# A change to a kernel

A Trainium2 kernel in Tile. Each change is traced through the code before it is run; then its result is given, and at the end why.

## The inputs

From the reference program:

~~~python
D_MODEL = 2048
BATCH = 1
SEQ = 256
DEPTH = 1
A_HEAD_DIM = 128
A_WIDTH = D_MODEL // 2
A_HEADS = A_WIDTH // A_HEAD_DIM
A_CHUNK = 64
B_HEAD_DIM = 128
B_WIDTH = D_MODEL // 2
B_HEADS = B_WIDTH // B_HEAD_DIM
Q_BLOCK = 128
D_FF = -(-(8 * D_MODEL) // (3 * 256)) * 256
N_IN = 4 * A_WIDTH + 3 * B_WIDTH + B_HEADS + 2 * D_MODEL
RMS_EPS = 1e-6
CHUNK = 64
N_META = 16
D_RWKV = 1024
RWKV_HEAD = 64
N_RWKV_HEADS = D_RWKV // RWKV_HEAD
D_DECAY_LORA = 64
D_AAA_LORA = 64
D_CONV = 1024
CONV_GROUP = 64
CONV_WIDTH = 3
LNX_EPS = 64e-5
RW_COLS = 4 * D_RWKV + D_DECAY_LORA + D_AAA_LORA
CV_COLS = 4 * D_CONV
IN_COLS = RW_COLS + CV_COLS
D_MIX = D_RWKV + D_CONV
_drawn_inputs = setup_inputs
def setup_inputs(seed=0):
    out = dict(first_inputs(seed))
    for name, value in second_inputs(seed + 1).items():
        if name != "x":
            out[name + "_2"] = value
    return out
def setup_inputs(seed=0):
    import zlib
    import numpy as np
    out = dict(_drawn_inputs(seed))
    spreads = {}
    factors = {'hgrn_norm_w': 4.455,
     'norm_mix_post': 2.983,
     'norm_ffn_pre': 3.057,
     'norm_ffn_post': 13.102,
     'w_lora_up_2': 5.448,
     'a0_2': 7.629,
     'k_k_2': 200.0,
     'k_a_2': 5.451,
     'lnx_g_2': 19.465,
     'lnx_b_2': 200.0,
     'b_fox_f': 5.033}
    for name, (base, spread) in spreads.items():
        noise = np.random.default_rng([zlib.crc32(name.encode()), seed]).standard_normal(out[name].shape)
        drawn = base * np.exp(spread * noise) if base else spread * noise
        out[name] = __import__('jax').numpy.asarray(drawn.astype(out[name].dtype))
    for name, factor in factors.items():
        out[name] = (out[name] * factor).astype(out[name].dtype)
    return out
~~~

## The kernel

This version passes the check below. Parts that the changes do not touch are left out, as marked.

~~~python
import math
from contextlib import ExitStack
import concourse.bass as bass
import concourse.tile as tile
from concourse import mybir
from concourse._compat import with_exitstack
from concourse.masks import make_identity
F32 = mybir.dt.float32
F32R = mybir.dt.float32r
U8 = mybir.dt.uint8
AF = mybir.ActivationFunctionType
ALU = mybir.AluOpType
AX = mybir.AxisListType
P = 128
D = 2048
S = 256
NM = 16
L = S + NM
KT = D // P
DFF = 5632
NH = 8
RMS_EPS = 1e-6
LNX_EPS = 64e-5
NEG = -1.0e30
WCH = 1024
EMH = math.exp(-0.5)
RATE2 = 1.2
def bc(ap, n):
    return ap.unsqueeze(len(ap.shape)).to_broadcast(list(ap.shape) + [n])
def bc_mid(ap, n):
    s = list(ap.shape)
    return ap.unsqueeze(1).to_broadcast([s[0], n] + s[1:])
# ... lines 33 to 41 left out
):
    nc = tc.nc
    pe, act, dve, pool = nc.tensor, nc.scalar, nc.vector, nc.gpsimd
    PSUM = bass.MemoryType.PSUM
    const = ctx.enter_context(tc.tile_pool(name="const", bufs=1))
    wpool = ctx.enter_context(tc.tile_pool(name="wpool", bufs=4))
    apool = ctx.enter_context(tc.tile_pool(name="apool", bufs=1))
    ps_acc = ctx.enter_context(tc.tile_pool(name="ps_acc", bufs=6, space=PSUM))
    ps_mix = ctx.enter_context(tc.tile_pool(name="ps_mix", bufs=2, space=PSUM))
    dram = ctx.enter_context(tc.tile_pool(name="dram", bufs=1, space=bass.MemoryType.DRAM))
    def acc_bank():
        b = ps_acc.tile([P, 512], F32, name="acc")
        return b
    def mix_bank():
        b = ps_mix.tile([P, 512], F32, name="mx")
        return b
    queue = []
    credit = [0.0]
    def step():
        while queue:
            try:
                return next(queue[0]) or 1.0
            except StopIteration:
                queue.pop(0)
        return 0.0
    def pump(n):
        credit[0] = min(credit[0] + n, n)
        with ExitStack() as es:
            if behind[0] is not None:
                for ins in splits[-1 - behind[0]]:
                    es.enter_context(tc.issue_after(ins.ins))
            while queue and credit[0] > 0.0:
                credit[0] -= step()
    def drain():
        while queue:
            step()
# ... lines 78 to 80 left out
    def split(hi, lo, src):
        return (
            act.copy(hi, src),
            dve.tensor_tensor(lo, src, hi.bitcast(F32), ALU.subtract),
        )
    AHEAD = 3
# ... lines 87 to 95 left out
    def plan_super(w2, c0, ncol, kts, ch=2):
        for k in range(0, len(kts), ch):
            plan.append((w2, kts[k], min(ch, len(kts) - k), c0, ncol))
    def plan_cols(w2, c0, ncol, kts, width=512, ch=2):
        for c in range(c0, c0 + ncol, width):
            plan_super(w2, c, min(width, c0 + ncol - c), kts, ch)
    def load_chunk():
# ... lines 103 to 109 left out
        st = wpool.tile([P, WCH], F32, name="st", bufs=3)
# ... lines 111 to 116 left out
    def issue_chunk():
# ... lines 118 to 120 left out
        if len(how) == 2:
            make, home = how
            src = make(st)
            if home is None:
                wh, wl = (wpool.tile([P, WCH], F32R, name=name) for name in ("wh", "wl"))
# ... lines 126 to 138 left out
        else:
            wh, wl = (wpool.tile([P, WCH], F32R, name=name)[:, :st.shape[1]] for name in ("wh", "wl"))
        with ExitStack() as es:
            hold.extend(hold_at.pop(len(splits), ()))
            while hold:
                es.enter_context(tc.issue_after(hold.pop().ins))
            splits.append(split(wh, wl, st))
        ready.append(tuple(w.rearrange("p (k n) -> p k n", n=ncol) for w in (wh, wl)))
    def next_chunk(k0, c0, ncol):
        _, pk, nk, pc, pn = plan[pos[1]]
        assert (pk, pc, pn) == (k0, c0, ncol), (plan[pos[1]], k0, c0, ncol)
        pos[1] += 1
        while len(splits) < min(len(plan), pos[1] + AHEAD):
            issue_chunk()
        return nk, ready.pop(0)
    def ahead(n):
        while len(splits) < min(len(plan), pos[1] + n):
            issue_chunk()
    def take():
        pos[1] += 1
        ahead(0)
        return ready.pop(0)
    def feat_super(c0, ncol, nkt, hilo, n, evac):
# ... lines 162 to 164 left out
        while k0 < nkt:
            nk, (wh, wl) = next_chunk(k0, c0, ncol)
            ops = [hilo(k0 + k) for k in range(nk)]
            for i, ((m, mw), a) in enumerate(zip(groups, accs)):
                wide = 2 * n <= 512
                av = a[:mw, :2 * n].rearrange("p (a t) -> p a t", a=2) if wide else a[:mw, :n]
                for k in range(nk):
# ... lines 172 to 174 left out
                    if wide:
                        pe.matmul(av, wh[:, k, m:m + mw], pair, start=first, stop=False)
                        mm_last[0] = pe.matmul(
                            av[:, 1, :], wl[:, k, m:m + mw], pair[:, 0, :], start=False, stop=last
                        )
                    else:
                        pe.matmul(av, wh[:, k, m:m + mw], pair[:, 0, :], start=first, stop=False)
                        pe.matmul(av, wh[:, k, m:m + mw], pair[:, 1, :], start=False, stop=False)
                        mm_last[0] = pe.matmul(av, wl[:, k, m:m + mw], pair[:, 0, :], start=False, stop=last)
                if k0 + nk == nkt:
                    evac(i, av)
            k0 += nk
            pump(rate[0])
    def total(dst, ps):
        act.copy(dst, ps[:, 1, :])
        return dve.tensor_tensor(dst, ps[:, 0, :], dst, ALU.add)
    def scaled(dst, ps, row):
        total(dst, ps)
        dve.tensor_tensor(dst, dst, row, ALU.mult)
    def tok_super(c0, kts, hilo, evac, ncol=512, head=0, tail=0, hook=None, early=False):
        width = min(ncol, 512)
        ch = 1024 // ncol if ncol > 512 else 2
# ... lines 197 to 201 left out
        def run(key, ci):
# ... lines 203 to 207 left out
            for k in range(nk):
                j = ci * ch + k
                hi, lo = (hilo(kts[j], tb)[:, i, tb * P:(tb + 1) * P] for i in range(2))
                wk, wm = (w[:, k, h * width:(h + 1) * width] for w in (wh, wl))
                pe.matmul(a, hi, wk, start=j == 0, stop=False)
                pe.matmul(a, lo, wk, start=False, stop=False)
                mm_last[0] = pe.matmul(a, hi, wm, start=False, stop=j == nkt - 1)
        for key in keys:
            for ci in range(head):
# ... lines 217 to 232 left out
    FC = 344
    OUT1_KT = list(range(8, 12)) + list(range(4)) + list(range(12, KT))
    OUT2_KT = list(range(4, 8))
    ALL_KT = list(range(KT))
# ... lines 237 to 246 left out
    SEVEN = range(1, 8)
    PAIRS = ((0, 1), (2, 3))
    PLAIN = list(range(4, KT))
    seven_home = [0]
    def plan_seven(c):
        w = w_ffn_in[0].rearrange("(k p) (h n) -> p k h n", p=P, h=2)
        box = {}
        def blocks(dst, k):
            nc.sync.dma_start(dst.rearrange("p (h n) -> p h n", n=512), w[:, k, :, c:c + 512])
        def load_st(k):
            st = wpool.tile([P, WCH], F32, name="st", bufs=3)
            blocks(st, k)
            return st
        def load_pair(p):
            if p == 0:
                box["x"], box["r"] = T(0), T(1)
            k0, k1 = PAIRS[p]
            blocks(box["r"][:, p * WCH:(p + 1) * WCH], k1)
            return load_st(k0)
        def xs(i, n=1):
            return box["x"][:, i * 512:(i + n) * 512]
        def rs(p, h):
            return box["r"][:, p * WCH + h * 512:p * WCH + h * 512 + 512]
        def make_e1(p, st):
            b11, b12 = st[:, :512], st[:, 512:]
            dve.tensor_tensor(xs(3 * p), b12, b11, ALU.subtract)
            dve.tensor_tensor(b12, rs(p, 1), b12, ALU.subtract)
            return st
        def make_e2(p, _):
            dve.tensor_tensor(xs(1 + p), rs(p, 1), xs(3 * p), ALU.subtract)
            return xs(2 * p, 2)
        def make_lt(_):
            r = box["r"].rearrange("p (q h n) -> p q h n", q=2, h=2)[:, :, 0, :]
            x = xs(1, 2).rearrange("p (q n) -> p q n", q=2)
            dve.tensor_tensor(x, r, x, ALU.subtract)
            return xs(1, 2)
        def add(load, make):
            plan.append((load, make, (None, None, None, None, 2, 8)[seven_home[0] % 6]))
            seven_home[0] += 1
        def plain(k):
            add(lambda: load_st(k), lambda st: st)
# ... lines 288 to 313 left out
    ident = const.tile([P, P], F32)
    make_identity(nc, ident)
    ones = const.tile([P, P], F32)
    dve.memset(ones, 1.0)
    eps_t = const.tile([P, 2], F32)
# ... lines 319 to 321 left out
    kpool = ctx.enter_context(tc.tile_pool(name="kpool", bufs=1, side="right"))
    mixers = ExitStack()
    cb1 = mixers.enter_context(tc.tile_pool(name="cb1", bufs=1, side="right"))
    tpool = mixers.enter_context(tc.tile_pool(name="tpool", bufs=1, side="right"))
    def T(i, dt=F32):
        t = tpool.tile([P, 2048], dt, name=f"t{i}")
        return t
    def T8(i, dt=F32):
        return T(i, dt).rearrange("p (k t) -> p k t", t=S)
    def T4(i):
        return T(i, F32R).rearrange("p (k a t) -> p k a t", a=2, t=S)
    scr_stack = ExitStack()
    scr = scr_stack.enter_context(tc.tile_pool(name="scr", bufs=2, side="right"))
    x2d = x[0]
    prow = scr.tile([P, 2, P], F32, name="prow", tag="qe1", bufs=1)
    pcol = const.tile([P, 2, P], F32)
# ... lines 338 to 340 left out
    def add_rows(key, ap, g):
        n = ap.shape[0]
        nc.gpsimd.dma_start(prow[fill[g]:fill[g] + n, g, :], ap)
        rows[key] = (g, fill[g])
        fill[g] += n
    def r128(ap):
        return ap.rearrange("(n p) -> n p", p=P)
    def pv(key, i, n=1):
        g, o = rows[key]
        return pcol[:, g, o + i:o + i + n]
    def param_cols(g):
        b = mix_bank()
        pe.transpose(b[:, :P], prow[:, g, :], ident)
        dve.tensor_copy(pcol[:, g, :], b[:, :P])
    xt = [T(i) for i in (6, 7)]
    def load_x(c0, n):
        for tb in range(2):
            cs = slice(c0, c0 + n)
            nc.sync.dma_start(xt[tb][:, cs], x2d[tb * P:(tb + 1) * P, cs])
    pre_row = scr.tile([16, P], F32, name="pre_row", tag="qe0", bufs=1)
# ... lines 361 to 372 left out
    pre_col = cb1.tile([P, 16], F32)
# ... lines 374 to 376 left out
    def operand(n=S):
        t = apool.tile([P, KT, 2, n], F32R, name="opnd")
        return t
    def split_pair(t, src):
        return split(t[:, :, 0, :], t[:, :, 1, :], src)
    ah = operand()
    def x_pair(kp):
        b = mix_bank()
        for j in range(2):
            for tb in range(2):
                k = 2 * kp + j
                pe.transpose(
                    b[:, j * S + tb * P:j * S + (tb + 1) * P], xt[tb][:, k * P:(k + 1) * P], ident
                )
        bv = b.rearrange("p (k t) -> p k t", t=S)
        h = scr.tile([P, 2, S], F32, name="hq", tag="lg")
        dve.tensor_tensor(h, bv, bc(pre_col[:, 2 * kp:2 * kp + 2], S), ALU.mult)
        hold[:] = split_pair(ah[:, 2 * kp:2 * kp + 2], h)
# ... lines 395 to 399 left out
    def h_ops0(k):
        while x_pairs[0] < min(KT // 2, k // 2 + 3):
            x_pair(x_pairs[0])
            x_pairs[0] += 1
        return h_ops(k)
    def h_ops(k):
        return ah[:, k]
    def h_tok(k, tb):
        return ah[:, k]
    ssq = cb1.tile([P, 2], F32)
    rst = cb1.tile([P, 2], F32)
    rr1 = cb1.tile([P, S], F32, name="rr1")
    dg = cb1.tile([P, S], F32)
    dg_last = [None]
    def inv_norm(dst, src):
        q = act.activation(dst, src, AF.Sqrt, scale=1.0 / D, bias=eps_r)
        dve.reciprocal(dst, dst)
        return q
    def spread(r2):
        dg_last[0] = dve.tensor_tensor(
            dg.rearrange("p (b t) -> p b t", t=P), bc_mid(ident, 2), bc(r2, P), ALU.mult
        )
        b = mix_bank()
        pe.matmul(b[:, :S], ones, dg, start=True, stop=True)
        return b[:, :S]
    def token_sums(b, parts):
        for tb in range(2):
            for i, t in enumerate(parts):
                pe.matmul(
                    b[:, tb:tb + 1], t[:, tb * P:(tb + 1) * P], ones[:, 0:1],
                    start=i == 0, stop=i == len(parts) - 1,
                )
    def row_scales():
        xsq = T(2)
        for tb in range(2):
            act.activation(xsq, xt[tb], AF.Square, accum_out=ssq[:, tb:tb + 1])
            yield
        inv_norm(rst, ssq)
        for _ in range(2):
            yield
        act.copy(rr1, spread(rst))
# ... lines 441 to 444 left out
    bfox = cb1.tile([P, NH], F32)
# ... lines 446 to 454 left out
    cmask = cb1.tile([P, P], F32)
# ... lines 456 to 460 left out
    up_f = const.tile([P, P], F32)
# ... lines 462 to 466 left out
    LEVELS = [16, 8, 4, 2, 1]
    lmask = cb1.tile([P, len(LEVELS), P], U8)
    def block_upper(lev):
        nb = P // lev
        bd = scr.tile([P, P], F32, name="bd", tag="z")
# ... lines 472 to 483 left out
    def level_masks():
        prev = block_upper(32)
        for li, lev in enumerate(LEVELS):
            bd = block_upper(lev)
            mt = scr.tile([P, P], F32, name="mt", tag="pt")
# ... lines 489 to 498 left out
    e127 = cb1.tile([P, P], F32)
    pool.memset(e127, 0.0)
    pool.memset(e127[:, P - 1:P], 1.0)
    lbt = cb1.tile([P, 5, NH], F32)
    omu = const.tile([P, 33], F32)
    oka = const.tile([P, 8], F32)
# ... lines 505 to 520 left out
    def feat_section(c0, evac):
        for s in range(2):
            feat_super(c0 + 512 * s, 512, KT, h_ops0, S, lambda i, ps, s=s: evac(4 * s + i, ps))
# ... lines 524 to 528 left out
    fz = cb1.tile([P, 5, 2, NH], F32)
    def ev_bv(s, tb, ps):
        n = min(FC, 1024 - FC * s)
        act.activation(bv[:, tb, FC * s:FC * s + n], ps[:, :n], AF.Copy, scale=rst[:, tb:tb + 1])
        if n < FC:
            act.activation(fz[:, 0, tb, :], ps[:, n:], AF.Copy, scale=rst[:, tb:tb + 1])
# ... lines 535 to 541 left out
    def pipeline(stages, n):
        for t in range(n + len(stages) - 1):
            for i in reversed(range(len(stages))):
                if 0 <= t - i < n:
                    stages[i](t - i)
                    yield
    exp_last = [None]
    def fox():
# ... lines 550 to 557 left out
        for tb in range(2):
            pe.transpose(b[:NH, tb * P:(tb + 1) * P], fz[:, 4, tb, :], ident)
        fc = scr.tile([NH, 2, S], F32, name="fc", tag="qe0", bufs=1)
        dve.memset(fc[:, 0, :], 1.0)
        dve.tensor_tensor_scan(fc[:, 1, :], fc[:, 0, :], b[:NH, :S], 0.0, ALU.mult, ALU.add)
        fc_dram = dram.tile([NH, S], F32, name="fc_dram")
# ... lines 564 to 568 left out
        def scores(hd):
            b = banks[hd] = mix_bank()
            pe.matmul(b[:, 0:P], bq[:, hd, 0:P], bk[:, hd, 0:P], start=True, stop=True)
            pe.matmul(b[:, P:3 * P], bq[:, hd, P:S], bk[:, hd, :], start=True, stop=True)
        def maxima(hd):
            b = banks.pop(hd)
            lg = lgs[hd] = scr.tile([P, 3 * P], F32, name="lg", tag="lg")
# ... lines 576 to 579 left out
            st8 = sts[hd] = scr.tile([P, 8], F32, name="st8")
# ... lines 581 to 587 left out
        def normalise(hd):
            lg, st8 = lgs[hd], sts.pop(hd)
            dve.reciprocal(st8[:, 6:8], st8[:, 4:6])
            dve.tensor_scalar(lg[:, 0:P], lg[:, 0:P], st8[:, 6:7], None, ALU.mult)
            dve.tensor_scalar(lg[:, P:], lg[:, P:], st8[:, 7:8], None, ALU.mult)
        def turn(hd):
            lg = lgs.pop(hd)
            b = mix_bank()
            for j in range(3):
                pe.transpose(b[:, j * P:(j + 1) * P], lg[:, j * P:(j + 1) * P], ident)
            pt = pts[hd] = scr.tile([P, 3 * P], F32, name="pt", tag="pt")
            act.copy(pt, b[:, :3 * P])
        def values(hd):
            pt = pts.pop(hd)
            b = mix_bank()
            pe.matmul(b[:, :S], bv[:, 0, hd * P:(hd + 1) * P], pt[:, 0:S], start=True, stop=False)
            pe.matmul(b[:, P:S], bv[:, 1, hd * P:(hd + 1) * P], pt[:, S:], start=False, stop=True)
            act.copy(ob[:, hd, :], b[:, :S])
        yield from pipeline([scores, maxima, normalise, turn, values], NH)
# ... lines 607 to 609 left out
    def ev_af(j, ps):
        sgn = scr.tile([P, S], F32, name="sgn", tag="pt")
        z = scr.tile([P, S], F32, name="z")
        scaled(z, ps, rr1)
        act.activation(ka[:, j, :], z, AF.Sigmoid, scale=-1.0)
        act.activation(sgn, z, AF.Sigmoid)
        pool.tensor_scalar(ka[:, j, :], ka[:, j, :], lbt[:, 4, j:j + 1], None, ALU.mult)
        pool.tensor_scalar(ba[:, j, :], sgn, lbt[:, 4, j:j + 1], lbt[:, 3, j:j + 1], ALU.mult, ALU.add)
    feat_section(1024, ev_af)
    def log_decay():
        for j in range(0, NH, 2):
            with tc.issue_after(exp_last[0].ins):
                act.activation(ba[:, j:j + 2, :], ba[:, j:j + 2, :], AF.Ln)
            yield
            for i in range(4):
                sl = ba[:, j + i // 2, (i % 2) * P:(i % 2 + 1) * P]
                dve.tensor_tensor_scan(sl, ones, sl, 0.0, ALU.mult, ALU.add)
# ... lines 627 to 632 left out
    def hgrn():
        qes = [scr.tile([P, 4, S], F32, name=f"qe{i}", bufs=1) for i in range(2)]
        kes = [scr.tile([P, 4, S], F32, name=f"ke{i}", bufs=1) for i in range(2)]
# ... lines 636 to 641 left out
        for g in range(2):
            hs = slice(4 * g, 4 * g + 4)
            bsc = None
            for lev in [128, 64, 32] + LEVELS:
                qe, ke = qes[par], kes[par]
                par ^= 1
                def v(t):
                    return t.rearrange("p h (n m) -> p (h n) m", m=2 * lev)
# ... lines 650 to 667 left out
                if lev == 128:
                    b = mix_bank()
                    for h in range(4):
                        pe.matmul(b[:, h * P:(h + 1) * P], ke[:, h, 0:P], qe[:, h, P:S], start=True, stop=True)
                    act.copy(scx, b.rearrange("p (h n) -> p h n", n=P))
                    yield
                    continue
                if lev >= 32:
                    for tb in range(2):
                        b = mix_bank()
                        b4 = b.rearrange("p (h n) -> p h n", n=P)
                        for n0 in range(0, P, 2 * lev):
                            r = slice(n0, n0 + lev)
                            c = slice(n0 + lev - 1, n0 + 2 * lev)
                            for h in range(4):
                                pe.matmul(
                                    b4[r, h, c], ke[:, h, tb * P + n0:tb * P + n0 + lev],
                                    qe[:, h, tb * P + c.start:tb * P + c.stop], start=True, stop=True,
                                )
                            act.copy(scs[r, tb, :, c], b4[r, :, c])
# ... lines 688 to 690 left out
                for tb in range(2):
# ... lines 692 to 694 left out
                    def asking(t):
                        return t.rearrange("p (n m) -> p n m", m=2 * lev)[:, :, lev - 1:]
                    for h in range(4):
                        for i in range(0, P, 64):
                            ks = slice(tb * P + i, tb * P + i + 64)
                            pe.matmul(
                                asking(b4[i:i + 64, h, i:i + 64]), ke[:, h, ks], asking(qe[:, h, ks]),
                                start=True, stop=True,
                            )
                    def all_asking(t):
                        return t.rearrange("p h (n m) -> p h n m", m=2 * lev)[:, :, :, lev - 1:]
# ... lines 706 to 711 left out
            dk = scr.tile([P, 2, 4], F32, name="dk")
# ... lines 713 to 715 left out
            b = mix_bank()
            pe.matmul(b[:, :8], e127, dk.rearrange("p b h -> p (b h)"), start=True, stop=True)
            dve.tensor_tensor(
                scs[:, :, :, P - 1], scs[:, :, :, P - 1], b[:, :8].rearrange("p (b h) -> p b h", h=4), ALU.add
            )
            yield
            for tb in range(2):
                b = mix_bank()
                for h in range(4):
# ... lines 725 to 727 left out
                    if tb == 1:
                        pe.matmul(o_, scx[:, h, :], va[:, 0, dsl], start=True, stop=False)
                    pe.matmul(o_, scs[:, tb, h, :], va[:, tb, dsl], start=tb == 0, stop=True)
                st8 = scr.tile([P, 12], F32, name="hst")
                on = scr.tile([P, 4, P], F32, name="on", tag="lg")
# ... lines 733 to 755 left out
    def ev_ag(j, ps):
        z = scr.tile([P, S], F32, name="z")
        scaled(z, ps, rr1)
        act.activation(ga_s[:, j, :], z, AF.Sigmoid)
        pool.tensor_tensor(ga_s[:, j, :], ga_s[:, j, :], z, ALU.mult)
    feat_section(3072, ev_ag)
    def cols(s, n=512):
        return slice(n * s, n * s + n)
# ... lines 764 to 770 left out
    def pre_b():
        up["b"] = [T4(3), T4(5)]
        for q in range(4):
            ks = slice(2 * q, 2 * q + 2)
            split_pair(up["b"][q // 2][:, 2 * (q % 2):2 * (q % 2) + 2], ob[:, ks, :])
            yield
            g = gb_t[q // 2][:, cols(q % 2, 1024)]
            with tc.issue_after(hgrn_last[0].ins):
                act.activation(g, g, AF.Sigmoid)
            yield
# ... lines 781 to 783 left out
    def ev_ga(s, tb, ps):
        with tc.issue_after(hgrn_last[0].ins):
            act.activation(ga_t[tb][:, cols(s)], ps, AF.Sigmoid, scale=rst[:, tb:tb + 1])
    for s in range(4):
        tok_super(7176 + 512 * s, ALL_KT, h_tok, lambda tb, ps, h, s=s: ev_ga(s, tb, ps))
    drain()
    def pre_a():
        for q in range(4):
            ks = slice(2 * q, 2 * q + 2)
            split_pair(up["a"][q // 2][:, 2 * (q % 2):2 * (q % 2) + 2], oa[:, ks, :])
            yield
    def up_ops(key):
        return lambda k, tb: up[key][k // 4][:, k % 4]
# ... lines 797 to 799 left out
    def ev_ub(s, tb, ps):
        g = gb_t[tb][:, cols(s)]
        dve.tensor_tensor(g, g, ps, ALU.mult)
# ... lines 803 to 806 left out
    scr = scr_stack.enter_context(tc.tile_pool(name="scr2", bufs=2, side="right"))
    mg = [T4(i) for i in (3, 4, 5, 6)]
    xr = [T(7), T(9)]
    for tb in range(2):
        nc.scalar.dma_start(xr[tb], x2d[tb * P:(tb + 1) * P, :])
    def row_of(vec):
        t = T(10)
        nc.gpsimd.dma_start(t, vec.partition_broadcast(P))
        return t
    wrow = row_of(norm_mix_post[0])
    turn_last = [None]
    rt_last = [None]
    def turn4(src):
        b = mix_bank()
        for i in range(4):
            turn_last[0] = pe.transpose(b[:, i * P:(i + 1) * P], src[:, i * P:(i + 1) * P], ident)
        return b.rearrange("p (k t) -> p k t", t=P)
    def tok(tb, c0=0):
        return slice(c0 + tb * P, c0 + tb * P + P)
    def ev_merge(s, tb, ps):
        t = ga_t[tb][:, cols(s)]
        dve.tensor_tensor(t, t, ps, ALU.mult)
        pool.tensor_tensor(t, t, gb_t[tb][:, cols(s)], ALU.add)
        queue.append(turn_merged(s, tb))
    def turn_merged(s, tb):
        b = turn4(ga_t[tb][:, cols(s)])
        split(mg[s][:, :, 0, tok(tb)], mg[s][:, :, 1, tok(tb)], b)
        yield
    for s in range(4):
        tok_super(512 * s, ALL_KT[:8], up_ops("a"), lambda tb, ps, h, s=s: ev_merge(s, tb, ps))
    def norm_join(yw, wrow, gkey, opnd, col0, sxx_in, sxx_out):
        sy = cb1.tile([P, 2, 6], F32, name="sy")
        sq = cb1.tile([P, 2, 8], F32, name="sq")
        rt = cb1.tile([P, 2], F32, name="rt")
        def ev(tb, i, ps):
            j = scr.tile([P, 512], F32, name="junk", bufs=2)
            q = act.activation(j, ps, AF.Square, accum_out=sy[:, tb, i:i + 1])
            if i == 0 and tb == 0:
                with tc.issue_after(q.ins):
                    act.preload_act_table(AF.Sqrt)
            if i == 3:
                rt_last[0] = act.activation(rt[:, tb:tb + 1], sy[:, tb, 3:4], AF.Sqrt, scale=1.0 / D, bias=sy[:, tb, 5:6])
                y = dve.tensor_tensor(yw(tb, 3), ps, wrow[:, cols(3)], ALU.mult)
                r = dve.reciprocal(rt[:, tb:tb + 1], rt[:, tb:tb + 1])
                return r
            if i == 2:
                dve.tensor_reduce(sy[:, tb, 4:5], sy[:, tb, 0:3], AX.X, ALU.add)
                dve.tensor_scalar(sy[:, tb, 5:6], sy[:, tb, 4:5], 1.0 / D, RMS_EPS, ALU.mult, ALU.add)
            dve.tensor_tensor(yw(tb, i), ps, wrow[:, cols(i)], ALU.mult)
            if i < 2:
                products(tb, i)
        def products(tb, i):
            j = scr.tile([P, 512], F32, name="junk", bufs=2)
            act.activation(j, yw(tb, i), AF.Square, accum_out=sq[:, tb, i:i + 1])
            j = scr.tile([P, 512], F32, name="junk2", bufs=1)
            dve.scalar_tensor_tensor(
                j, yw(tb, i), 1.0, xr[tb][:, cols(i)], ALU.mult, ALU.mult, accum_out=sq[:, tb, 4 + i:5 + i]
            )
        joined = [0, 0]
        turned = [0, 0]
        def join(tb):
            c = joined[tb]
            joined[tb] += 1
            if c >= 2:
                products(tb, c)
            x_ = xr[tb][:, cols(c)]
            return dve.scalar_tensor_tensor(x_, yw(tb, c), rt[:, tb:tb + 1], x_, ALU.mult, ALU.add)
        def turn(tb):
            c = turned[tb]
            turned[tb] += 1
            if joined[tb] <= c:
                join(tb)
            b = turn4(xr[tb][:, cols(c)])
            for i in range(4):
                k = 4 * c + i
                hi, lo = (opnd[:, k, a, tok(tb, col0)] for a in range(2))
                act.activation(hi, b[:, i, :], AF.Copy, scale=pv(gkey, k))
                dve.scalar_tensor_tensor(lo, b[:, i, :], pv(gkey, k), hi.bitcast(F32), ALU.mult, ALU.subtract)
        def need(k, tb, ahead=2):
            while turned[tb] <= min(3, (k + ahead) // 4):
                turn(tb)
        def sums():
            while min(turned) < 4:
                yield
            tot = scr.tile([P, 2, 2], F32, name="tot", bufs=1)
            dve.tensor_reduce(tot[:, 0, :], sq[:, :, 0:4], AX.X, ALU.add)
            dve.tensor_reduce(tot[:, 1, :], sq[:, :, 4:8], AX.X, ALU.add)
            dve.tensor_tensor(sxx_out, rt, tot[:, 0, :], ALU.mult)
            dve.scalar_tensor_tensor(sxx_out, tot[:, 1, :], 2.0, sxx_out, ALU.mult, ALU.add)
            dve.tensor_tensor(sxx_out, sxx_out, rt, ALU.mult)
            dve.tensor_tensor(sxx_out, sxx_out, sxx_in, ALU.add)
        return ev, join, turn, need, sums
    ssq1 = cb1.tile([P, 2], F32)
    ssq2 = cb1.tile([P, 2], F32)
    rst2 = cb1.tile([P, 2], F32)
    rst3 = cb1.tile([P, 2], F32)
    fo = operand()
    y_t = [T(0), T(1)]
    ev, join, turn, need, sums = norm_join(
        lambda tb, i: y_t[tb][:, cols(i)], wrow, "ffn_pre", fo, 0, ssq, ssq1
    )
    def ev_o(s, tb, ps):
        ev(tb, s, ps)
        if s == 3:
            for _ in range(2):
                join(tb)
    def early(what, key, ci):
        if what == "tail" and key[0] == 1 and ci == 1:
            turn(0)
        if what == "head" and key[0] == 0 and ci == 1:
            turn(1)
    for s in range(4):
        if s == 3:
            spare[:] = [2, 8]
        tok_super(
            512 * s, ALL_KT, lambda k, tb: mg[k // 4][:, k % 4], lambda tb, ps, h, s=s: ev_o(s, tb, ps),
            tail=3 if s == 3 else 0, hook=early,
        )
    def scale2():
        yield from sums()
        inv_norm(rst2, ssq1)
        yield
    hid = {}
    def hid_at(k):
        if k // 8 not in hid:
            hid[k // 8] = T8((3, 4, 5, 6, 2, 8)[k // 8])
        return hid[k // 8][:, k % 8]
    def f_ops(k, tb):
        need(k, tb)
        return fo[:, k]
    def turn_hid(s, tb, t):
        b = turn4(t)
        k = 4 * s
        hid_at(k)
        act.copy(hid[k // 8][:, k % 8:k % 8 + 4, tok(tb)], b)
        yield
    sums7 = []
    def token_sums7():
        need(3, 0)
        need(3, 1)
        af = scr.tile([P, 4, S], F32, name="af", tag="hh", bufs=3)
# ... lines 948 to 951 left out
        sm = scr.tile([P, 2, 4, P], F32, name="sm", tag="hh", bufs=3)
# ... lines 953 to 962 left out
    def seven_super(s):
        def mm3(a, hilo, chunk, i, first, last):
            hi, lo = hilo
            wk, wm = (w[:, i, :] for w in chunk)
            pe.matmul(a, hi, wk, start=first, stop=False)
            pe.matmul(a, lo, wk, start=False, stop=False)
            mm_last[0] = pe.matmul(a, hi, wm, start=False, stop=last)
        def act_op(k, tb):
            return [fo[:, k, i, tok(tb)] for i in range(2)]
        def sum_op(p, j):
            return [sums7[0][:, i, p, j] for i in range(2)]
# ... lines 974 to 976 left out
        def product(hilo, ci, slot):
            a = acc_bank()
            for p in range(2):
                mm3(a, hilo(p), e[p][ci], slot(p), p == 0, p == 1)
            return a
        p1 = product(lambda p: act_op(PAIRS[p][0], 0), 0, lambda p: 0)
        c11 = scr.tile([P, 512], F32, name="sg")
# ... lines 984 to 987 left out
        u2 = scr.tile([P, 512], F32, name="junk", bufs=2)
        dve.tensor_tensor(u2, p6, c11, ALU.add)
        c21 = scr.tile([P, 512], F32, name="sg")
        dve.tensor_tensor(c21, p7, u2, ALU.add)
        p5 = product(lambda p: sum_op(p, 0), 1, lambda p: p)
        up = scr.tile([P, 2, 512], F32, name="up", tag="hh", bufs=3)
# ... lines 994 to 997 left out
        for p in range(2):
            lr = take()
            ahead(4 + p)
            mm3(p2, act_op(PAIRS[p][1], 0), lr, 0, p == 0, False)
            mm3(p3, sum_op(p, 3), lr, 1, p == 0, False)
        def plain(i, k, chunk, first=False, last=False):
            mm3(accs[i], act_op(k, i // 2), chunk, i % 2, first, last)
        n = len(PLAIN)
        for j, k in enumerate(PLAIN[:n - 2]):
# ... lines 1007 to 1011 left out
            if j == 1:
                lt = take()
                ahead(5)
                for p in range(2):
                    mm3(p4, act_op(PAIRS[p][1], 1), lt, p, False, False)
                pump(rate[0])
        tail = [take(), take()]
# ... lines 1019 to 1030 left out
    for s in range(DFF // 512):
# ... lines 1032 to 1035 left out
        def ev_gate(tb, ps, h):
            sg[tb] = scr.tile([P, 512], F32, name="sg")
            act.activation(sg[tb], ps, AF.Silu, scale=rst2[:, tb:tb + 1])
        def ev_hid(tb, ps, h):
            t = scr.tile([P, 512], F32, name="ht")
            dve.scalar_tensor_tensor(t, ps, rst2[:, tb:tb + 1], sg[tb], ALU.mult, ALU.mult)
            queue.append(turn_hid(s, tb, t))
# ... lines 1043 to 1050 left out
    rr3 = const.tile([P, L], F32)
    mrow = T(0)[:NM, :]
    msc = scr.tile([P, 4, S], F32, name="msc", tag="hh", bufs=3)
# ... lines 1054 to 1064 left out
    bm = mix_bank()
    pe.matmul(bm[:, :NM], ones, mred, start=True, stop=True)
    inv_norm(rr3[:, :NM], bm[:, :NM])
    dve.tensor_tensor(mcol, mcol, bc(pv("in_g", 0, KT), NM), ALU.mult)
    split_pair(xo[:, :, :, :NM], mcol)
    HN = DFF // P // 2
    hq = {}
    hpos = [0]
    def hid_ops(k, tb, s):
        p = HN * s + k // 2
        while hpos[0] < min(2 * HN, p + 2):
            c = hpos[0] % HN
            hq[hpos[0]] = scr.tile([P, 2, 2, S], F32R, name="hh", bufs=3)
            hid_at(2 * c)
            split_pair(hq[hpos[0]], hid[c // 4][:, 2 * (c % 4):2 * (c % 4) + 2, :])
            hpos[0] += 1
        return hq[p][:, k % 2]
# ... lines 1082 to 1088 left out
    def ev_down(s, tb, ps, h):
        ev(tb, 2 * s + h, ps)
        if s == 1 and h == 1:
            for _ in range(2):
                joins = join(tb)
            if tb == 1:
                for i in (4, 5):
                    hold_at[list(home_of)[0] + i] = [joins, rt_last[0]]
    for s in range(2):
        tok_super(
# ... lines 1099 to 1102 left out
    def at_work(n, after):
        b = mix_bank()
        for _ in range(n):
            with tc.issue_after(after.ins):
                after = pe.matmul(b[:, :2 * P], ident, pcol.rearrange("p a n -> p (a n)"), start=True, stop=True)
    at_work(5, mm_last[0])
    turn(0)
    at_work(2, turn_last[0])
    def scale3():
        yield from sums()
        inv_norm(rst3, ssq2)
        act.copy(rr3[:, NM:], spread(rst3))
        yield
    def x_ops0(k):
        for tb in range(2):
            need(k, tb)
        return xo[:, k]
    queue.append(scale3())
    def x_ops(t0):
        return lambda k: xo[:, k, :, t0:]
    def ev_shift(dst, mi, ps, t0, z=None):
        n = L - t0
        if z is None:
            z = rw.tile([P, L], F32, name="z", bufs=2)
# ... lines 1127 to 1136 left out
    def sec(c0, t0, evac):
        feat_super(c0, 512, KT, x_ops(t0), L - t0, evac)
    def k_proj(hf, ops, z):
        kT = kpool.tile([P, 4, L], F32, name="k")
        feat_super(1024 + 512 * hf, 512, KT, ops, L,
                   lambda i, ps: ev_shift(kT[:, i, :], 8 + 4 * hf + i, ps, 0, z()))
        return kT
    x2_dram = dram.tile([2, 2, P, 1024], F32, name="x2tok")
    def keep_residual():
        for hf in range(2):
            for tb in range(2):
                nc.scalar.dma_start(x2_dram[tb, hf], xr[tb][:, 1024 * hf:1024 * hf + 1024])
        yield
    queue.append(keep_residual())
    lt = kpool.tile([P, L], F32, name="lt")
    z_scr = lambda: scr.tile([P, L], F32, name="z", tag="junk", bufs=2)
    def ev_lora(i, ps):
        ev_shift(lt, 32, ps, 0, z_scr())
        act.activation(lt[0:64, :], lt[0:64, :], AF.Tanh)
# ... lines 1156 to 1161 left out
    mixpool = b2stack.enter_context(tc.tile_pool(name="mixpool", bufs=1, side="right"))
    mixt = mixpool.tile([P, KT, S], F32, name="mixt")
    rwstack = ExitStack()
    rw = rwstack.enter_context(tc.tile_pool(name="rw", bufs=1, side="right"))
    def r4(name, n=L, tag=""):
        t = rw.tile([P, 4, L], F32, name=name, tag=tag or name)
        return t[:, :, :n]
    def conv_half(hf):
        u = rw.tile([P, 4, S + 2], F32, name="u")
        n = S + 2
        def ev_c(i, ps):
            dve.tensor_tensor(u[:, i, :], ps, rr3[:, T14:], ALU.mult)
        def ev_h(i, ps):
            z = rw.tile([P, L], F32, name="z", bufs=2)
            f = 4 * hf + i
            o = mixt[:, 8 + f, :]
            dve.tensor_tensor(z[:, :n], ps, rr3[:, T14:], ALU.mult)
            dve.tensor_tensor(u[:, i, :], u[:, i, :], z[:, :n], ALU.mult)
            act.activation(o, u[:, i, 2:], AF.Copy, scale=pv("conv2", f))
            dve.scalar_tensor_tensor(o, u[:, i, 1:n - 1], pv("conv1", f), o, ALU.mult, ALU.add)
            dve.scalar_tensor_tensor(o, u[:, i, 0:n - 2], pv("conv0", f), o, ALU.mult, ALU.add)
        def ev_g(i, ps):
            z = rw.tile([P, L], F32, name="z", bufs=2)
            g = rw.tile([P, S], F32, name="g", bufs=2)
            o = mixt[:, 8 + 4 * hf + i, :]
            scaled(z[:, :S], ps, rr3[:, NM:])
            act.activation(g, z[:, :S], AF.Sigmoid)
            dve.tensor_tensor(z[:, :S], z[:, :S], o, ALU.mult)
            dve.tensor_tensor(o, z[:, :S], g, ALU.mult)
        def ev_b(i, ps):
            g = rw.tile([P, S], F32, name="g", bufs=2)
            o = mixt[:, 8 + 4 * hf + i, :]
            scaled(g, ps, rr3[:, NM:])
            dve.tensor_tensor(o, o, g, ALU.mult)
# ... lines 1196 to 1200 left out
    def r_proj(hf):
        rT = r4("r", S)
        sec(512 * hf, T14, lambda i, ps: ev_shift(rT[:, i, :], 4 * hf + i, ps, T14))
        return rT
    def v_proj(hf):
        vf = rw.tile([P, 48 + 4 * L], F32, name="v")
        pool.memset(vf[:, 0:48], 0.0)
        vT = vf[:, 48:].rearrange("p (a t) -> p a t", t=L)
        sec(2048 + 512 * hf, 0, lambda i, ps: ev_shift(vT[:, i, :], 16 + 4 * hf + i, ps, 0))
        return vT, vf
    def g_proj(hf):
        def ev(i, ps):
            g = rw.tile([P, S], F32, name="g", bufs=2)
            f = 4 * hf + i
            ev_shift(mixt[:, f, :], 24 + f, ps, T14)
            act.activation(g, mixt[:, f, :], AF.Sigmoid)
            dve.tensor_tensor(mixt[:, f, :], mixt[:, f, :], g, ALU.mult)
        sec(3072 + 512 * hf, T14, ev)
    def c64(t, pi):
        return t.rearrange("p a (c t) -> p a c t", t=64)[:, :, pi::2, :]
    def rwkv(hf, kT, src):
        f0 = 4 * hf
        ARm = rw.tile([P, 4, 32], F32, name="ARm")
        BKm = rw.tile([P, 4, 64], F32, name="BKm")
        vm = rw.tile([P, 4, 64], F32, name="vm")
# ... lines 1226 to 1229 left out
        for j in range(4):
            f = f0 + j
            bs = [mix_bank(), mix_bank()]
            for i in range(2):
                r = slice(64 * i, 64 * i + 64)
                pe.matmul(bs[i][:, :L], wlu[r, f * P:(f + 1) * P], lt[r, :], start=True, stop=True)
            act.activation(sw[:, j, :], bs[0][:, :L], AF.Sigmoid, bias=wa0[:, f:f + 1])
            act.activation(aa[:, j, :], bs[1][:, :L], AF.Sigmoid, bias=wa0[:, 8 + f:9 + f])
# ... lines 1238 to 1245 left out
        for j in range(4):
            b = mix_bank()
            pe.matmul(b[:, :L], bd64, tmp[:, j, :], start=True, stop=True)
            dve.tensor_scalar(tmp[:, j, :], b[:, :L], 1e-24, None, ALU.max)
        yield 1.6
# ... lines 1251 to 1268 left out
        AR = rw.tile([P, 2, 4, 2, 2, 64], F32, name="AR")
        BK = rw.tile([P, 2, 4, 2, 2, 64], F32, name="BK")
# ... lines 1271 to 1293 left out
        SS = rw.tile([P, 2, 4, 2, 2, P], F32, name="SS")
        SSm = rw.tile([64, 8, 32], F32, name="SSm")
        nd = dram.tile([72, 32, 32], F32, name="nd")
        xd = dram.tile([72, 1024], F32, name="xd")
        for pi in range(2):
            for pp in range(2):
                bs = [mix_bank(), mix_bank()]
                for i in range(4):
                    p, cp = 2 * pp + i // 2, i % 2
                    for h in range(2):
                        q = slice(64 * h, 64 * h + 64)
                        pe.matmul(
                            bs[h][:, i * P:(i + 1) * P],
                            BK[q, pi, p, cp].rearrange("p a t -> p (a t)"),
                            AR[q, pi, p, cp].rearrange("p a t -> p (a t)"),
                            start=True, stop=True,
                        )
                for h in range(2):
# ... lines 1312 to 1327 left out
        for h in range(2):
            q = slice(64 * h, 64 * h + 64)
            b = mix_bank()
            for p in range(4):
                pe.matmul(b[0:64, p * 32:(p + 1) * 32], BKm[q, p, :], ARm[q, p, :], start=True, stop=True)
            dve.tensor_tensor(
                SSm.rearrange("p (a h) t -> p a h t", h=2)[:, :, h, :],
# ... lines 1335 to 1337 left out
        decs = rw.tile([P, 4, 4], F32, name="decs")
# ... lines 1339 to 1343 left out
        for j in range(4):
            b = mix_bank()
            pe.matmul(b[:, :S], bd64, tmp[:, j, :S], start=True, stop=True)
            dve.tensor_tensor(rT[:, j, :], b[:, :S], vT[:, j, NM:], ALU.mult)
            if j % 2:
# ... lines 1349 to 1352 left out
        X = r4("X", tag="kk").rearrange("p a t -> p (a t)")[:72, :1024].rearrange("p (s t) -> p s t", t=32)
        XT = r4("XT", tag="tmp").rearrange("p a t -> p (a t)")[:72, :1024].rearrange("p (s t) -> p s t", t=32)
        pool.memset(X, 0.0)
        pool.memset(X.rearrange("p s t -> p (s t)")[:, ::33], 1.0)
        BKt = rw.tile([P, 2, 4, 2, P], F32, name="BKt")
        BKmt = r4("BKmt", P, tag="ein")[:64]
        UV = rw.tile([P, 2, 4, 2, P], F32, name="UV")
        UVm = rw.tile([64, 4, P], F32, name="UVm")
        def turn_values(i):
            b = mix_bank()
            n = P if i < 2 else 64
            for p in range(4):
                pe.transpose(b[0:n, p * P:(p + 1) * P], vf[:, p * L + P * i:p * L + P * i + n], ident)
            bv3 = b.rearrange("p (a t) -> p a t", t=P)
            if i > 0:
                act.copy(UV[0:64, 1, :, i - 1, :], bv3[0:64])
            if i < 2:
                act.copy(UV[64:P, 0, :, i, :], bv3[64:P])
        def turn_meta(src_t, dst, r):
            b = mix_bank()
            for p in range(4):
                pe.transpose(b[0:64, p * P:(p + 1) * P], src_t[:, p, :], ident)
            act.copy(dst[r], b[r, :].rearrange("p (a t) -> p a t", t=P))
        def turn_keys(pi, hp):
            b = mix_bank()
            for i in range(4):
                p, cp = 2 * hp + i // 2, i % 2
                pe.transpose(b[:, i * P:(i + 1) * P], BK[:, pi, p, cp].rearrange("p a t -> p (a t)"), ident)
            act.copy(
                BKt[:, pi, 2 * hp:2 * hp + 2].rearrange("p a c t -> p (a c) t"),
                b.rearrange("p (a t) -> p a t", t=P),
            )
# ... lines 1385 to 1403 left out
        TT = rw.tile([P, 16, 64], F32, name="TT", tag="v")
        TTm = rw.tile([32, 8, 32], F32, name="TTm")
        DD = r4("DD", tag="a").rearrange("p a t -> p (a t)")[:, :1024].rearrange("p (s t) -> p s t", t=64)
# ... lines 1407 to 1409 left out
        while turns:
            turns.pop(0)()
        src["turned"] = True
        yield 1.1
        yield 1.1
# ... lines 1415 to 1425 left out
        Z = r4("Z", P, tag="kk")
        Zd = r4("Zd", P, tag="tmp")
        pool.memset(Z, 0.0)
        Rm = rw.tile([32, 512], F32, name="Rm", tag="s2", bufs=2)
        b = mix_bank()
        for i in range(8):
            p, h = i // 2, i % 2
            pe.matmul(
                b[0:32, i * 64:(i + 1) * 64], SSm[32:64, i, :], UVm[32:64, p, 64 * h:64 * h + 64],
                start=True, stop=True,
            )
        act.activation(Rm, b[0:32, :], AF.Copy, scale=-1.0)
# ... lines 1438 to 1441 left out
        for i in range(8):
            pe.matmul(
                b[0:32, i * 64:(i + 1) * 64], TTm[:, i, :], Rm[:, i * 64:(i + 1) * 64], start=True, stop=True
            )
        act.copy(UVm[0:32].rearrange("p a t -> p (a t)"), b[0:32, :])
        yield
        QQ = rw.tile([P, 512], F32, name="QQ", tag="s2", bufs=2)
        bs = [mix_bank(), mix_bank()]
        for i in range(16):
            p, cp, h = i // 4, (i // 2) % 2, i % 2
            for pi in range(2):
                a = 64 * pi
                pe.matmul(
                    bs[pi][a + 32:a + 64, i * 32:(i + 1) * 32],
                    SS[a:a + 32, pi, p, cp, h, a + 32:a + 64], DD[a:a + 32, i, 0:32],
                    start=True, stop=True,
                )
        for pi in range(2):
# ... lines 1460 to 1463 left out
        for i in range(8):
            p, h = i // 2, i % 2
            q = slice(64 * h, 64 * h + 64)
            pe.matmul(
                b[q, p * P + 64 * h:p * P + 64 * h + 64], BKmt[:, p, q], UVm[:, p, q], start=True, stop=True
            )
        for h in range(2):
# ... lines 1471 to 1474 left out
        for i in range(16):
            for pi in range(2):
                a = 64 * pi
                pe.matmul(
                    bs[pi][a:a + 32, i * 32:(i + 1) * 32],
                    QQ[a + 32:a + 64, i * 32:(i + 1) * 32], TT[a + 32:a + 64, i, 32:64],
                    start=True, stop=True,
                )
        for pi in range(2):
# ... lines 1484 to 1488 left out
        Y = r4("Y", tag="a").rearrange("p a t -> p (a t)")[:, :1024].rearrange("p (c a t) -> p c a t", c=2, t=P)
        def group_norm(cp):
            yv = Y[:, cp].rearrange("p a (h t) -> p (a h) t", t=64)
            ls = rw.tile([P, 3, 8], F32, name="ls")
# ... lines 1493 to 1520 left out
        for c in range(4):
# ... lines 1522 to 1526 left out
            for p in range(4):
                pe.matmul(b3[:, p, :], AR[:, pi, p, cp].rearrange("p a t -> p (a t)"), Z[:, p, :], start=p == 0, stop=False)
            for p in range(4):
                for h in range(2):
                    e = slice(64 * h, 64 * h + 64)
                    pe.matmul(
                        b3[ra, p, e], SS[ro, pi, p, cp, h, a:a + 64], UV[ro, pi, p, cp, e],
                        start=False, stop=p == 3 and h == 1,
                    )
            R = rw.tile([P, 4, P], F32, name="R", tag="s2", bufs=2)
# ... lines 1537 to 1546 left out
            for p in range(4):
                for h in range(2):
                    e = slice(64 * h, 64 * h + 64)
                    pe.matmul(b23[ra, p, e], TT[ra, 4 * p + 2 * cp + h, :], R[ra, p, e], start=True, stop=True)
            act.copy(UV[ra, pi, :, cp, :], b23[ra])
            if c >= 2:
                next(norm0)
            yield
            if c < 3:
                b4 = mix_bank().rearrange("p (a t) -> p a t", t=P)
                for p in range(4):
                    for h in range(2):
                        q = slice(64 * h, 64 * h + 64)
                        pe.matmul(b4[q, p, q], BKt[:, pi, p, cp, q], UV[:, pi, p, cp, q], start=True, stop=True)
                for h in range(2):
                    q = slice(64 * h, 64 * h + 64)
                    dve.tensor_tensor(Z[q, :, q], Zd[q, :, q], b4[q, :, q], ALU.add)
            for p in range(4):
                for h in range(2):
                    e = slice(64 * h, 64 * h + 64)
                    pe.matmul(
                        b3[ro, p, e], SS[:, pi, p, cp, h, o:o + 64], UV[:, pi, p, cp, e],
                        start=False, stop=p == 3 and h == 1,
                    )
            act.copy(Y[ro, cp], b3[ro])
# ... lines 1572 to 1575 left out
    prow2 = rw.tile([16, P], F32, name="prow2")
# ... lines 1577 to 1580 left out
    wa0 = rw.tile([P, 16], F32, name="wa0")
    dve.tensor_copy(wa0, b[:, :16])
    rmask = rw.tile([P, L], F32, name="rmask")
# ... lines 1584 to 1586 left out
    bd64 = rw.tile([P, P], F32, name="bd64")
# ... lines 1588 to 1590 left out
    swap = rw.tile([P, P], F32, name="swap")
    dve.tensor_copy(swap[:, 0:64], ident[:, 64:P])
    dve.tensor_copy(swap[:, 64:P], ident[:, 0:64])
    mk = rw.tile([P, 2, P], F32, name="mk")
# ... lines 1595 to 1600 left out
    mkm = rw.tile([64, 32], F32, name="mkm")
# ... lines 1602 to 1604 left out
    wlu = rw.tile([P, 1024], F32, name="wlu")
# ... lines 1606 to 1625 left out
    x0 = [rw.tile([P, 2, 2, S], F32R, name="x0", tag="wlu"), rw.tile([P, 4, 2, S], F32R, name="x1", tag="BK")]
# ... lines 1627 to 1630 left out
    def mix_ops(k):
        if k not in OUT1_KT:
            return mo[:, k]
        i = OUT1_KT.index(k)
        while done[0] < min(12, i // 2 * 2 + 6):
            j = OUT1_KT[done[0]]
            split_pair(mo[:, j:j + 2], mixt[:, j:j + 2, :])
            done[0] += 2
        return mo[:, k] if i >= N0 else x0[0][:, i] if i < 2 else x0[1][:, i - 2]
    xt2 = [mixt[:, 8:12, :], mixt[:, 12:16, :], mixt[:, 0:4, :], rw.tile([P, 4, S], F32, name="x3", tag="u")]
    def x_cols(tb, s):
        return xt2[2 * tb + s // 2][:, 2 * (s % 2):2 * (s % 2) + 2, :].rearrange("p a t -> p (a t)")
    def ev_part(s, tb, ps):
        if s == 0 and tb == 0:
            for i in range(4):
                nc.scalar.dma_start(xt2[i].rearrange("p a t -> p (a t)"), x2_dram[i // 2, i % 2])
        dve.tensor_tensor(x_cols(tb, s), x_cols(tb, s), ps, ALU.add)
# ... lines 1648 to 1652 left out
    gfr = rw.tile([P, D], F32, name="gfr", tag="AR")
    nc.gpsimd.dma_start(gfr, norm_f_g.partition_broadcast(P))
    fs = rw.tile([P, 2, 8], F32, name="fs")
    def ev_last(h, ps):
        xs = x_cols(1, 3)[:, 256 * h:256 * h + 256]
        dve.tensor_tensor(xs, xs, ps, ALU.add)
        sqj = rw.tile([P, 512], F32, name="sqj", tag="s2", bufs=2)
        act.activation(sqj[:, :256], xs, AF.Square, accum_out=fs[:, 1, 3 + h:4 + h])
    def ev_out(s, tb, ps):
        xs = x_cols(tb, s)
        dve.tensor_tensor(xs, xs, ps, ALU.add)
        sqj = rw.tile([P, 512], F32, name="sqj", tag="s2", bufs=2)
        act.activation(sqj, xs, AF.Square, accum_out=fs[:, tb, s:s + 1])
        if s < 2 + tb:
            pool.tensor_tensor(xs, xs, gfr[:, 512 * s:512 * s + 512], ALU.mult)
# ... lines 1668 to 1694 left out
    for tb in range(2):
        for s in range(2, 4):
            parts = 2 if (s, tb) == (3, 1) else 1
            for h in range(parts):
                cs = slice(512 * h // parts, 512 * (h + 1) // parts)
                a = acc_bank()[:, :512 // parts]
                for k in OUT2_KT:
# ... lines 1702 to 1704 left out
                    hi, lo = (mix_ops(k)[:, i, tb * P:(tb + 1) * P] for i in range(2))
                    pe.matmul(a, hi, wh, start=k == OUT2_KT[0], stop=False)
                    pe.matmul(a, lo, wh, start=False, stop=False)
                    pe.matmul(a, hi, wl, start=False, stop=k == OUT2_KT[-1])
                if parts == 2:
                    ev_last(h, a)
# ... lines 1711 to 1715 left out
_INS = [
# ... lines 1717 to 1722 left out
_OUT_SHAPE = (1, S, D)
def kernel(**inputs):
    import numpy as _np
    import concourse.bacc as _bacc
    from concourse.bass_utils import run_bass_kernel_spmd as _run
    nc = _bacc.Bacc("TRN2", target_bir_lowering=False, num_devices=1)
    arrays, args = {}, []
    for name in _INS:
        a = _np.ascontiguousarray(inputs[name])
        arrays[f"in_{name}_dram"] = a
        args.append(
            nc.dram_tensor(f"in_{name}_dram", a.shape, mybir.dt.from_np(a.dtype), kind="ExternalInput").ap()
        )
    args.append(nc.dram_tensor("out_0_dram", _OUT_SHAPE, F32, kind="ExternalOutput").ap())
    with tile.TileContext(nc) as tc:
        fused_two_blocks(tc, *args)
    r = _run(nc, [arrays], core_ids=[0])
    return r.results[0]["out_0_dram"]
~~~

## The check

Each version is built for the chip and then run in the instruction-level simulator with its race detector on. The run must end, and the outputs must be finite and agree with the reference within bounds. A version can fail by a data race, a semaphore race, a deadlock, NaN or inf, wrong values, a read of memory that it has not written, or a refusal by the build. The simulator fills memory that was never written with NaN and refuses most reads of bytes that still belong to an earlier tile. Tile gives a tile its slot at its first write; tiles of one tag take their slots in the order in which the code first writes them, while other ready work may be reordered; a deadlock over slots is found when the kernel is built.

## Change 1, to the kernel above

~~~diff
--- before.py
+++ after.py
@@ -855,9 +855,12 @@
             dve.tensor_tensor(yw(tb, i), ps, wrow[:, cols(i)], ALU.mult)
             if i < 2:
                 products(tb, i)
-        def products(tb, i):
+        def squares(tb, i):
             j = scr.tile([P, 512], F32, name="junk", bufs=2)
             act.activation(j, yw(tb, i), AF.Square, accum_out=sq[:, tb, i:i + 1])
+        def products(tb, i, both=True):
+            if both:
+                squares(tb, i)
             j = scr.tile([P, 512], F32, name="junk2", bufs=1)
             dve.scalar_tensor_tensor(
                 j, yw(tb, i), 1.0, xr[tb][:, cols(i)], ALU.mult, ALU.mult, accum_out=sq[:, tb, 4 + i:5 + i]
@@ -868,7 +871,7 @@
             c = joined[tb]
             joined[tb] += 1
             if c >= 2:
-                products(tb, c)
+                products(tb, c, False)
             x_ = xr[tb][:, cols(c)]
             return dve.scalar_tensor_tensor(x_, yw(tb, c), rt[:, tb:tb + 1], x_, ALU.mult, ALU.add)
         def turn(tb):
@@ -888,6 +891,10 @@
         def sums():
             while min(turned) < 4:
                 yield
+            for i in (2, 3):
+                for tb in range(2):
+                    with tc.issue_after(rt_last[0].ins):
+                        squares(tb, i)
             tot = scr.tile([P, 2, 2], F32, name="tot", bufs=1)
             dve.tensor_reduce(tot[:, 0, :], sq[:, :, 0:4], AX.X, ALU.add)
             dve.tensor_reduce(tot[:, 1, :], sq[:, :, 4:8], AX.X, ALU.add)
~~~

### Trace

1. The hunks, in order.
 - Hunk 1 splits `products`. `squares(tb, i)` takes the ACT Square of `yw(tb, i)` into a `junk` tile (tag `junk`, 2 slots) with `accum_out=sq[:, tb, i:i + 1]`. `products` calls it only if `both`, and keeps the DVE product into `junk2` and `sq[:, tb, 4 + i]`.
 - Hunk 2: `join` at c >= 2 passes `False`, so only the DVE half runs there.
 - Hunk 3: `sums`, once `min(turned)` is 4, runs `squares` for i = 2, 3 and tb = 0, 1 under `tc.issue_after(rt_last[0].ins)`, ahead of the reduces.

2. Is every column of `sq` written once before `dve.tensor_reduce(tot[:, 0, :], sq[:, :, 0:4], ...)`? Columns 0 and 1 come from `ev`, where `if i < 2: products(tb, i)` keeps the default `both=True`. Columns 2 and 3, for both tb, come from the new loop, traced just above the reduce. Columns 4 and 5 come from `ev`; 6 and 7 come from `join` with c = 2, 3, and `min(turned) == 4` means `turn` has forced every join. All 16 entries have a writer, and Tile makes the reduce wait for the ACT writes.

3. Does `yw(tb, 2)` still hold the same value that late? `join` writes `x_ = xr[tb][:, cols(c)]`, only reading `yw`. `turn` writes `opnd`. The last write of `yw(tb, i)` is `dve.tensor_tensor(yw(tb, i), ps, wrow...)` in `ev`. The Square therefore gives the same number at either place, whereas `xr`, which does change in `join`, is read only by the DVE half that stayed before it.

4. Names: `squares` is defined in `norm_join` before either caller runs. `rt_last` is a list filled at i == 3 of `ev`, on ACT; the squares are on ACT too, so the edge applies. It points back to an instruction traced before any column 3 was complete, so it cannot form a cycle by itself. At the second `norm_join` the list has been refilled by that join's own `ev`.

5. Slots of `junk`: two fewer squares come from each tb's joins and four come from `sums`. Each tile is written by one ACT instruction and read by nobody, so its slot returns when that instruction ends. Later takers, `u2` and `z_scr`, come after. `tot` is first written after the loop and `junk2` keeps its order. No slot is held across another request.

6. Can the first join's `y_t = [T(0), T(1)]` be overtaken by `box["x"], box["r"] = T(0), T(1)` in `load_pair`? Both tags have one slot. A new tile gets the slot at its first write, after release of the old one, and that release counts every accessor, the new squares included. The data cannot be overwritten early. What remains is a circular wait.

7. The circular wait would need squares held behind a seven-chunk split. `pump` puts queue work behind `splits[-1 - behind[0]]` only if `behind[0]` is not None. Trips, if s = 0 has 16 one-k chunks: `need(k, tb)` reaches turn index 3 at (k + 2) // 4 = 3, so k = 10. At k = 2 it turns index 1, at k = 6 index 2. After chunk 10, `pos` is 11 and `AHEAD = 3` gives 14 splits of that plan, up to chunk 13; the first seven chunk would be 16. One pump later it is 14. A split chosen then would belong to s = 0 and would not need T(0) or T(1). The exact chunking is left out (tok_super and the lines near 1032), as is `behind`; nothing printed makes the cycle.

8. Is the trace position of `rst2` or `rst3` moved? `sums` yields exactly as before: the loop adds no `yield`. `inv_norm(rst2, ssq1)` and `rr3` are traced in the same generator step, so `ev_gate` and `ev_shift` still find them written.

9. Second join: its `yw` is in left-out lines, as are the homes of the splits tied to `hold_at`. The old last readers in `turn` at k = 10 sit just ahead of the pump that runs `sums`; the printed lines name no reuse of that storage between them.

10. Operand rules: ACT Square from SBUF to SBUF with an accumulator is the form `ev` already issues after `yw`. Each `accum_out` is a separate [P, 1] column. ACT reads of `yw` beside the DVE `join` are reads together, and the tile is SBUF, so no bank collision applies.

11. Weighing: no fault stands. The riskiest access is the late read of `yw(tb, 3)` against reuse of T(0) and T(1); the release after all accessors covers the data, and the k = 10 trip covers the circular wait. The forecast is that the version should pass, with doubt left on the unprinted homes.

Verdict before the run: it passes the check (chance of passing: 86 in 100).

### Result

The version passed the check.

## Why change 1 passed

A near version read memory that it had not written, or went out of bounds:

~~~text
RuntimeError: Attempt to read data for sbuf tensor rr3_10055 (id: 1503) accessed memory that's partially uninitialized
~~~

From that version to this one:

~~~diff
--- before.py
+++ after.py
@@ -894,6 +894,6 @@
             for i in (2, 3):
                 for tb in range(2):
-                    squares(tb, i)
-                yield
+                    with tc.issue_after(rt_last[0].ins):
+                        squares(tb, i)
             tot = scr.tile([P, 2, 2], F32, name="tot", bufs=1)
             dve.tensor_reduce(tot[:, 0, :], sq[:, :, 0:4], AX.X, ALU.add)
~~~

The change could most easily have broken where the trace of `act.copy(rr3[:, NM:], spread(rst3))` falls. `scale3` reaches it only through `yield from sums()`, and each `yield` hands control back to `pump`. Tile orders a read only behind writes traced before it, so the copy must be traced before any evacuation that reads `rr3`.

With two k per chunk, `need` completes the last turn at k = 10, since (10 + 2) // 4 = 3. Two pumps then remain, after the chunks at k = 10 and k = 12, because `evac(i, av)` of the chunk at k = 14 precedes that chunk's pump. At one step per pump (`rate` is not printed), the passing version runs all four squares and the copy in the first pump.

The near version's `yield` after each `i` spends those two pumps on the squares, so an evacuation is traced before the copy. Its message, a read of partly uninitialized `rr3`, fits: the columns below `NM` already come from `inv_norm(rr3[:, :NM], bm[:, :NM])`. The reading instruction is not named; likely an evacuation such as `ev_shift`. The two lines replaced that `yield` and added `issue_after`; the message concerns the `yield`.

On a chip. No chip run of this version is shown, and a pass in the simulator leaves that open.

The trace in hindsight. The forecast was right. Step 8 decided it: `sums` gains no `yield`, so `inv_norm` and the `rr3` copy stay in the same generator step. It did not count the pumps left, which the near run shows to be the margin.

Step 4's "traced before any column 3 was complete" holds for column 3 of `sq`, which only the new loop writes, but is false for that of `yw`: `rt_last[0]` is overwritten for each tb, so its last value is traced after the other tb's `yw(tb, 3)` write and before only its own. Its claim of no cycle survives, since the edge still points backward.

Step 7 rested on an assumed chunking and on left-out lines, step 9 on unprinted homes. The pass settles both doubts for this build: no slot deadlock and no stale `yw` read.

To carry over. When work moves inside a generator that a pump steps, count the yields before its writes against the pumps left before the first traced reader; here two more yields left `rr3` partly unwritten.
